# A change to a kernel

A Trainium2 kernel in Tile for eight cores. Each change is traced through the code before it is run; then its result is given, and at the end why.

## The inputs

From the reference program:

~~~python
D_MODEL = 1024
BATCH = 1
SEQ = 1024
DEPTH = 1
CHUNK = 64
HEAD_DIM = 64
EPS = 1e-6
ROPE_THETA = 10000.0
A_HEADS = 4
A_LEFT_CHUNKS = 8
A_BAND = (A_LEFT_CHUNKS + 1) * CHUNK
REL_CLIP = 128
B_HEADS = 4
IDX_HEADS = 4
IDX_DIM = 64
TOPK_MAX = 256
Q_BLOCK = 128
C_WIDTH = 512
C_BLOCKS = 8
C_BLOCK_DIM = C_WIDTH // C_BLOCKS
C_CONV = 4
LRU_C = 8.0
N_BRANCH = 3
A_WIDTH = A_HEADS * HEAD_DIM
B_WIDTH = B_HEADS * HEAD_DIM
MIX_WIDTH = A_WIDTH + B_WIDTH + C_WIDTH
D_FF = -(-8 * D_MODEL // (3 * 256)) * 256
IN_SPLITS = (A_WIDTH, A_WIDTH, A_WIDTH,
             B_WIDTH, B_WIDTH, B_WIDTH,
             IDX_HEADS * IDX_DIM, IDX_DIM, IDX_HEADS,
             C_WIDTH, C_WIDTH,
             N_BRANCH * D_MODEL)
D_IN = sum(IN_SPLITS)
kernel_name = "hybrid_chunk_attn_dsa_rglru_gated"
~~~

The reference program's inputs, by name, type and shape, before any split over the cores:

~~~text
x: bfloat16 [1, 1024, 1024]
g_mix: bfloat16 [1, 1024]
w_in: bfloat16 [1, 1024, 5956]
qk_gain_a: bfloat16 [1, 2, 64]
rel_bias: bfloat16 [1, 4, 257]
qk_gain_b: bfloat16 [1, 2, 64]
g_idx_k: bfloat16 [1, 64]
conv_w: bfloat16 [1, 4, 512]
conv_b: bfloat16 [1, 512]
lru_wa: bfloat16 [1, 8, 64, 64]
lru_ba: bfloat16 [1, 512]
lru_wx: bfloat16 [1, 8, 64, 64]
lru_bx: bfloat16 [1, 512]
lru_lambda: bfloat16 [1, 512]
b_gate: bfloat16 [1, 3072]
w_branch: bfloat16 [1, 1024, 1024]
w_out: bfloat16 [1, 1024, 1024]
g_ffn: bfloat16 [1, 1024]
w_ffn_in: bfloat16 [1, 1024, 5632]
w_ffn_out: bfloat16 [1, 2816, 1024]
~~~

## The kernel

This version passes the check below. Parts that the changes do not touch are left out, as marked.

~~~python
import numpy as np
from concourse import mybir, bass
import concourse.tile as tile
from concourse.libnrt import PhysicalAddress
from concourse.replica_groups import logical_to_physical_core_id
from concourse.kernels.custom_comms.operand import get_peer_info
F32 = mybir.dt.float32
F16 = mybir.dt.float16
BF = mybir.dt.bfloat16
ALU = mybir.AluOpType
ACT = mybir.ActivationFunctionType
AX = mybir.AxisListType
CORES = ("core_a", "core_b", "hbm")
RG = [list(range(8))]
NEG = -1e30
NBIS = 12
def input_shard_spec():
    return {
        "x": (None, CORES, None),
        "conv_w": (None, None, CORES),
        "conv_b": (None, CORES),
        "b_gate": (None, CORES),
        "lru_wa": (None, CORES, None, None),
        "lru_wx": (None, CORES, None, None),
        "lru_ba": (None, CORES),
        "lru_bx": (None, CORES),
        "lru_lambda": (None, CORES),
    }
# ... lines 29 to 47 left out
def kernel(tc, ins, outs):
# ... lines 49 to 62 left out
    io8_d = nc.inline_tensor(np.tile(np.arange(1, 9, dtype=np.float32), (128, 1)), name="io8_tab")
    V, S, PE, gp, SP = nc.vector, nc.scalar, nc.tensor, nc.gpsimd, nc.sync
    with ExitStack() as es:
        cp = es.enter_context(tc.sbuf_pool(name="const", bufs=1))
        ap_ = es.enter_context(tc.sbuf_pool(name="acts", bufs=1))
        wp = es.enter_context(tc.sbuf_pool(name="wts", bufs=12))
        dp = es.enter_context(tc.tile_pool(name="scr", bufs=1, space=bass.MemoryType.DRAM))
        pmm = es.enter_context(tc.psum_pool(name="pmm", bufs=2))
        ptr = es.enter_context(tc.psum_pool(name="ptr", bufs=2))
        psc = es.enter_context(tc.psum_pool(name="psc", bufs=2))
        def dep(a, b, sync=True):
            tc.add_manual_dep(a.ins, b.ins.name, mybir.DependencyInfo(
                mybir.DependencyClass.Sync if sync else mybir.DependencyClass.NoSync,
                mybir.DependencyReason.DATA), reason="order")
        wq = []
        depth = [3]
        def wdma(o, i, after=None):
            d = SP.dma_start(out=o, in_=i)
            if after is not None:
                dep(d, after)
            if len(wq) >= depth[0]:
                dep(d, wq[-depth[0]])
            wq.append(d)
            return d
        def wcols(view, c0, n, after=None, nm="w"):
            t = wp.tile([128, 8, 512], BF, name=nm, tag="w")
            for k in range(0, 8, 4):
                wdma(t[:, k:k + 4, :n], view[:, k:k + 4, c0:c0 + n], after)
            return t
        fl = lambda a: a.rearrange("p a b -> p (a b)")
        kiA = cp.tile([128, 8, 128], F16, name="kiA", tag="kiA")
        hTas = [wp.tile([128, 8, 4, 128], F16, name="hTa%d" % q, tag="w") for q in range(2)]
        kvBa = wp.tile([128, 8, 512], F16, name="kvBa", tag="w")
        kAa = wp.tile([66, 8, 512], F16, name="kAa", tag="w")
        vAa = wp.tile([128, 8, 256], F16, name="vAa", tag="w")
        ycT = cp.tile([128, 4, 128], F16, name="ycT")
        gts = wp.tile([128, 24, 128], F16, name="gts", tag="w")
# ... lines 100 to 107 left out
        def send(i, dst, src, **kw):
            if not kw:
                kw = dict(repeat="R p f -> S p R f")
            inc = cc.remote_dma_broadcast_einops(dst, src, remote_sem=cc.sems[i], **kw)
            cc.wait_inc(cc.sems[i], inc, acquire=[dst])
        S.preload_act_table_set("natural_log_exp_and_others")
        x = cp.tile([128, 1024], BF, name="x")
        SP.dma_start(out=x[:], in_=ins["x"][0])
        wi = ins["w_in"][0].rearrange("(k p) c -> p k c", p=128)
        id16 = cp.tile([128, 128], F16, name="id16")
        SP.dma_start(out=id16[:], in_=id16_d[:])
        gmr = cp.tile([1, 1024], BF, name="gmr")
        gfr = cp.tile([1, 1024], BF, name="gfr")
        ones1 = cp.tile([1, 128], BF, name="ones1")
        gp.memset(ones1[:], 1.0)
        def bcast(row):
            res = []
            for hf in range(2):
                p = pmm.tile([128, 512], F32, name="pgb", tag="mm")
                PE.matmul(p[:], lhsT=ones1[:], rhs=row[:, hf * 512:(hf + 1) * 512], start=True, stop=True)
                res.append(p)
            return res
        SP.dma_start(out=gmr[:], in_=ins["g_mix"][:, :])
        w_idx = wcols(wi, 1536, 324)
        pid = SP.partition_id()
        ppid = PE.partition_id()
        win = [(ppid + (4 + j)) % 8 for j in range(5)]
        rope = cp.tile([128, 2, 64], F32, name="rope")
        SP.dma_start(out=rope[:], in_=rope_d[bass.ds(pid * 128, 128), :].rearrange("p (a b) -> p a b", a=2))
        gains = cp.tile([128, 5, 64], BF, name="gains")
        SP.dma_start(out=gains[:, 2, :], in_=ins["g_idx_k"][0].partition_broadcast(128))
        rbt = cp.tile([128, 2, 4], BF, name="rbt")
        rel = ins["rel_bias"][0]
        rb4 = cp.tile([4, 1], BF, name="rb4")
        idb = cp.tile([128, 2, 128], BF, name="idb")
        w_cxy = wp.tile([128, 8, 192], BF, name="w_cxy", tag="w")
        wdma(w_cxy[:, :, 0:64], wi[:, :, bass.ds(pid * 64 + 1860, 64)])
        wdma(w_cxy[:, :, 64:128], wi[:, :, bass.ds(pid * 64 + 2372, 64)])
        w_a0 = wp.tile([128, 8, 512], BF, name="w_a0", tag="w")
        for k in range(0, 8, 4):
            wdma(w_a0[:, k:k + 4, :], wi[:, k:k + 4, 0:512])
        prm = cp.tile([8, 128], BF, name="prm")
        eps = cp.tile([128, 1], F32, name="eps")
# ... lines 151 to 154 left out
        bgr = cp.tile([3, 128], BF, name="bgr")
        gp.dma_start(out=bgr[:], in_=ins["b_gate"][0].rearrange("(c d) -> c d", c=3))
        eps2 = cp.tile([128, 1], F32, name="eps2")
        gp.memset(eps2[:], 1e-30)
        pm = cp.tile([128, NBIS, 2], F32, name="pm")
# ... lines 160 to 164 left out
        Tt = cp.tile([128, NBIS + 1], F32, name="Tt")
        gp.memset(Tt[:, 0:1], 0.0)
        wax = cp.tile([128, 2, 128], BF, name="wax")
        gp.memset(wax[:], 0.0)
        cxh = cp.tile([128, 516], F16, name="cxh")
        gp.memset(cxh[0:64, 0:3], 0.0)
        rev = cp.tile([4, 384], BF, name="rev")
        gp.memset(rev[:], 0.0)
        CB = cp.tile([128, 3, 64], F32, name="CB")
        SB = cp.tile([128, 3, 64], F32, name="SB")
        GA = cp.tile([128, 2, 64], F32, name="GA")
        def rope_gain(j):
            gp.tensor_tensor(out=CB[:, j, :], in0=rope[:, 0, :], in1=gains[:, j, :], op=ALU.mult)
            gp.tensor_tensor(out=SB[:, j, 0:32], in0=rope[:, 1, 0:32], in1=gains[:, j, 32:64], op=ALU.mult)
            gp.tensor_tensor(out=SB[:, j, 32:64], in0=rope[:, 1, 32:64], in1=gains[:, j, 0:32], op=ALU.mult)
            if j == 0:
                gp.tensor_scalar(out=CB[:, 0, :], in0=CB[:, 0, :], scalar1=0.125, scalar2=None, op0=ALU.mult)
                gp.tensor_scalar(out=SB[:, 0, :], in0=SB[:, 0, :], scalar1=0.125, scalar2=None, op0=ALU.mult)
        rope_gain(2)
        gp.tensor_copy(w_cxy[:, :, 128:192], w_cxy[:, :, 0:64])
        def rstd(ss, n, cnt, nm):
            l = cp.tile([128, cnt], F32, name=nm + "_l")
            S.activation(l[:], ss, ACT.Ln, scale=1.0 / n, bias=eps[:])
            r = cp.tile([128, cnt], F32, name=nm + "_r")
            S.activation(r[:], l[:], ACT.Exp, scale=-0.5)
            return r
        def transpose(src, n, warm=0):
            t = ptr.tile([128, 8, 128], F16, name="tr", tag="tr")
            for j in range(warm):
                PE.transpose(t[:, j % n, :], id16[:], id16[:])
            for j in range(n):
                PE.transpose(t[:, j, :], src(j), id16[:])
            return t
        def norm_T(src, r, g, nm, warm=0):
            h = ap_.tile([128, 1024], F16, name=nm, tag="h")
            res = []
            for q in range(2):
                c = slice(q * 512, q * 512 + 512)
                V.scalar_tensor_tensor(out=h[:, c], in0=src[:, c], scalar=r[:], in1=g[q][:], op0=ALU.mult, op1=ALU.mult)
                t = transpose(lambda j: h[:, q * 512 + j * 128:q * 512 + (j + 1) * 128], 4, warm if q == 0 else warm // 8)
                hT = cp.tile([128, 4, 128], F16, name=nm + "T%d" % q)
                (S.copy if q == 0 else V.tensor_copy)(hT[:], t[:, 0:4, :])
                res.append(hT)
            return res
        junk = ap_.tile([128, 1024], BF, name="sq", tag="jk")
        ssx = cp.tile([128, 1], F32, name="ssx")
        S.activation(junk[:], x[:], ACT.Square, accum_out=ssx[:])
        for j in range(2):
            S.dma_start(out=rbt[:, j, :], in_=rel[:, j * 128:(j + 1) * 128].rearrange("h t -> t h"))
        S.dma_start(out=rb4[:], in_=rel[:, 256:257])
        S.dma_start(out=idb[:], in_=idb_d[:].rearrange("p (a b) -> p a b", a=2))
        rx = rstd(ssx[:], 1024, 1, "x")
        hTq = norm_T(x, rx, bcast(gmr), "h")
        def proj(w, c0, n):
            p = pmm.tile([128, 512], F32, name="mm", tag="mm")
            for k in range(8):
                PE.matmul(p[:, :n], lhsT=hTq[k // 4][:, k % 4, :], rhs=w[:, k, c0:c0 + n], start=(k == 0), stop=(k == 7))
            return p
        pk = proj(w_idx, 256, 64)
        pz = pmm.tile([128, 512], F32, name="mm", tag="mm")
        for k in range(8):
            PE.matmul(pz[:, 0:256], lhsT=hTq[k // 4][:, k % 4, :], rhs=w_idx[:, k, 0:256], start=(k == 0), stop=(k == 7))
        for k in range(8):
            PE.matmul(pz[:, 256:260], lhsT=hTq[k // 4][:, k % 4, :], rhs=w_idx[:, k, 320:324], start=(k == 0), stop=(k == 7))
        sqi = ap_.tile([128, 64], BF, name="sqi", tag="jk")
        ssk = cp.tile([128, 1], F32, name="ssk")
        kz = cp.tile([128, 64], F32, name="kz")
        V.tensor_copy(kz[:], pk[:, 0:64])
        S.activation(sqi[:], kz[:], ACT.Square, accum_out=ssk[:])
        rk = rstd(ssk[:], 64, 1, "ki")
        kA = cp.tile([128, 64], F32, name="kA")
        kB = cp.tile([128, 64], F32, name="kB")
        V.tensor_tensor(out=kB[:, 0:32], in0=kz[:, 32:64], in1=SB[:, 2, 0:32], op=ALU.mult)
        V.tensor_tensor(out=kB[:, 32:64], in0=kz[:, 0:32], in1=SB[:, 2, 32:64], op=ALU.mult)
        V.tensor_tensor(out=kA[:], in0=kz[:], in1=CB[:, 2, :], op=ALU.mult)
        V.tensor_tensor(out=kA[:], in0=kA[:], in1=kB[:], op=ALU.add)
        ki2 = cp.tile([128, 2, 64], F16, name="ki2")
        bc = lambda a, n: a.unsqueeze(1).broadcast_to([128, n, a.shape[-1]])
        V.tensor_scalar(out=ki2[:], in0=bc(kA[:], 2), scalar1=rk[:], scalar2=None, op0=ALU.mult)
        t = transpose(lambda j: fl(ki2[:]), 1)
        kiT = cp.tile([128, 128], F16, name="kiT")
        ki_done = S.copy(kiT[:], t[:, 0, :])
        send(0, kiA[:], kiT[:])
        send(1, hTav[0], fl(hTq[0][:]))
        send(2, hTav[1], fl(hTq[1][:]))
        zi = cp.tile([128, 260], F32, name="zi")
        V.tensor_copy(zi[:], pz[:, :260])
        zq = zi[:, 0:256].rearrange("p (a b) -> p a b", a=4)
        qA = cp.tile([128, 4, 64], F32, name="qA")
        qB = cp.tile([128, 4, 64], F32, name="qB")
        V.tensor_tensor(out=qA[:], in0=zq, in1=bc(rope[:, 0, :], 4), op=ALU.mult)
        V.tensor_tensor(out=qB[:, :, 0:32], in0=zq[:, :, 32:64], in1=bc(rope[:, 1, 0:32], 4), op=ALU.mult)
        V.tensor_tensor(out=qB[:, :, 32:64], in0=zq[:, :, 0:32], in1=bc(rope[:, 1, 32:64], 4), op=ALU.mult)
        qi = cp.tile([128, 256], F16, name="qi")
        V.tensor_tensor(out=qi[:].rearrange("p (a b) -> p a b", a=4), in0=qA[:], in1=qB[:], op=ALU.add)
        pr = pmm.tile([128, 512], F32, name="prb", tag="mm")
        PE.matmul(pr[:4, 0:128], lhsT=rbt[:, 1, :], rhs=idb[:, 1, :], start=True, stop=True)
        PE.matmul(pr[:4, 128:256], lhsT=rbt[:, 0, :], rhs=idb[:, 1, :], start=True, stop=True)
        rb4f = cp.tile([4, 1], F32, name="rb4f")
        S.copy(rb4f[:], rb4[:])
        S.activation(rev[:, 0:128], rev[:, 0:128], ACT.Identity, bias=rb4f[:])
        S.copy(rev[:, 128:384], pr[:4, 0:256])
        t = transpose(lambda j: qi[:, j * 128:(j + 1) * 128], 2)
        qiT = cp.tile([128, 2, 128], F16, name="qiT")
        V.tensor_copy(qiT[:], t[:, 0:2, :])
        gp.tensor_copy(prm[:, 64:128], prm[:, 0:64])
        pq = ptr.tile([128, 512], F32, name="pq", tag="tr")
        PE.matmul(pq[:, 0:8], lhsT=prm[:], rhs=idb[:8, 0, 0:8], start=True, stop=True)
        PE.matmul(pq[:, 8:11], lhsT=bgr[:], rhs=idb[:3, 0, 0:3], start=True, stop=True)
        PE.matmul(pq[:, 11:15], lhsT=rb4[:].broadcast_to([4, 128]), rhs=idb[:4, 0, 0:4], start=True, stop=True)
        smp = cp.tile([128, 15], F32, name="smp")
        S.copy(smp[:], pq[:, 0:15])
        smf = cp.tile([128, 16], F32, name="smf")
        S.activation(smf[:, 5:6], smp[:, 7:8], ACT.Abs)
        S.activation(smf[:, 6:7], smf[:, 5:6], ACT.Exp, scale=-1.0)
        S.activation(smf[:, 7:8], smf[:, 6:7], ACT.Ln, bias=1.0)
        gp.tensor_scalar(out=smf[:, 1:3], in0=smp[:, 5:7], scalar1=0.5, scalar2=None, op0=ALU.mult)
        gp.tensor_scalar(out=smf[:, 8:11], in0=smp[:, 8:11], scalar1=0.5, scalar2=None, op0=ALU.mult)
        sp = smf[:, 3:4]
        gp.tensor_scalar(out=smf[:, 4:5], in0=smp[:, 7:8], scalar1=-1.0, scalar2=0.0, op0=ALU.mult, op1=ALU.max)
        gp.tensor_tensor(out=sp, in0=smf[:, 4:5], in1=smf[:, 7:8], op=ALU.add)
        cc2 = cp.tile([128, 2], F32, name="cc2")
        gp.tensor_scalar(out=cc2[:, 0:1], in0=sp, scalar1=4.0, scalar2=None, op0=ALU.mult)
        gp.tensor_scalar(out=cc2[:, 1:2], in0=sp, scalar1=-4.0, scalar2=None, op0=ALU.mult)
        dw = cp.tile([128, 4, 128], F16, name="dw")
# ... lines 290 to 294 left out
        adm = cp.tile([128, 16], BF, name="adm")
# ... lines 296 to 299 left out
        rev_d = dp.tile([4, 384], BF, name="rev_d")
        rvw = SP.dma_start(out=rev_d[:], in_=rev[:])
        w_ab = wp.tile([128, 8, 512], BF, name="w_ab", tag="w")
        for k in range(0, 8, 4):
            wdma(w_ab[:, k:k + 4, 0:256], wi[:, k:k + 4, 512:768])
        HM = ap_.tile([128, 4, 640], BF, name="HM", tag="HM")
# ... lines 306 to 309 left out
        w_g = wp.tile([128, 8, 384], BF, name="w_g", tag="w")
        for k in range(0, 8, 4):
            wdma(w_g[:, k:k + 4, :], wi[:, k:k + 4, bass.ds(pid * 384 + 2884, 384)])
        h16 = cp.tile([128, 384], F16, name="h16")
# ... lines 314 to 317 left out
        qaT = cp.tile([66, 4, 128], F16, name="qaT")
# ... lines 319 to 324 left out
        io8 = cp.tile([128, 8], F32, name="io8")
        SP.dma_start(out=io8[:], in_=io8_d[:])
        acc = ap_.tile([128, 1024], F32, name="acc", tag="acc")
        def i_scores(hh, outs_):
            b0 = 64 * (hh % 2)
            for c in range(2):
                PE.matmul(outs_[c], lhsT=qiT[b0:b0 + 64, hh // 2, :],
                          rhs=kiA[b0:b0 + 64, c * 4:(c + 1) * 4, :], start=True, stop=True)
        sc0 = psc.tile([128, 1024], F32, name="sc", tag="sc")
        sc1 = psc.tile([128, 1024], F32, name="sc", tag="sc")
        sc2 = [ptr.tile([128, 512], F32, name="sch", tag="tr") for _ in range(2)]
# ... lines 336 to 338 left out
        sc3 = psc.tile([128, 1024], F32, name="sc", tag="sc")
        i_scores(3, [sc3[:, 0:512], sc3[:, 512:1024]])
        wsc = lambda hh: zi[:, 256 + hh:257 + hh]
        V.tensor_scalar(out=acc[:], in0=sc0[:], scalar1=0.0, scalar2=wsc(0), op0=ALU.max, op1=ALU.mult)
        for hh, ps in ((1, [sc1[:]]), (2, [t_[:] for t_ in sc2]), (3, [sc3[:]])):
            rl = ap_.tile([128, 1024], F32, name="rl", tag="rl", bufs=2)
            n_ = 1024 // len(ps)
            for q, p_ in enumerate(ps):
                S.activation(rl[:, q * n_:(q + 1) * n_], p_, ACT.Relu)
            V.scalar_tensor_tensor(out=acc[:], in0=rl[:], scalar=wsc(hh), in1=acc[:], op0=ALU.mult, op1=ALU.add)
        gp.tensor_scalar(out=GA[:, 0, :], in0=gains[:, 3, :], scalar1=0.125, scalar2=None, op0=ALU.mult)
        gp.tensor_copy(GA[:, 1, :], gains[:, 4, :])
        S.copy(HM[:, :, 0:384], smp[:, 11:15].unsqueeze(2).broadcast_to([128, 4, 384]))
        v4 = lambda a: a.rearrange("p (g n) d -> p g n d", g=2)
        h4 = lambda a: a.unsqueeze(1).broadcast_to([128, 4, a.shape[-1]])
        pza = proj(w_a0, 0, 512)
        za = ap_.tile([128, 8, 64], F32, name="za", tag="zqk", bufs=2)
        S.copy(fl(za[:]), pza[:, :512])
        ssa = cp.tile([128, 8], F32, name="ssa")
        sqa = ap_.tile([128, 8, 64], F32, name="sqa", tag="sqqk", bufs=2)
        for n in range(8):
            S.activation(sqa[:, n, :], za[:, n, :], ACT.Square, accum_out=ssa[:, n:n + 1])
        eq0 = ap_.tile([128, 1024], F16, name="eq0", tag="P", bufs=3)
        gp.tensor_scalar(out=eq0[:], in0=acc[:], scalar1=0.0, scalar2=None, op0=ALU.is_equal)
        pA = pmm.tile([128, 512], F32, name="pA", tag="mm")
        pB = pmm.tile([128, 512], F32, name="pB", tag="mm")
        def cxy(ks):
            for p_, c0, r0 in ((pA, 0, 0), (pB, 64, 4)):
                for k in ks:
                    PE.matmul(p_[:], lhsT=w_cxy[:, k, c0:c0 + 128], rhs=hTas[k // 4][:, r0:r0 + 4, k % 4, :],
                              start=(k == 0), stop=(k == 7))
        cxy(range(0, 4))
        cxy(range(4, 8))
        tk = cp.tile([128, 16], F32, name="tk")
        V.tensor_reduce(out=tk[:, 0:1], in_=acc[:], axis=AX.X, op=ALU.max, apply_absolute_value=True)
        V.tensor_scalar(out=tk[:, 1:2], in0=tk[:, 0:1], scalar1=1e-30, scalar2=4.0, op0=ALU.max, op1=ALU.mult)
        V.reciprocal(tk[:, 2:3], tk[:, 1:2])
        s16 = ap_.tile([128, 1024], F16, name="s16", tag="s16")
        V.scalar_tensor_tensor(out=c16(s16[:]), in0=c16(acc[:]), scalar=tk[:, 2:3], in1=admb, op0=ALU.mult, op1=ALU.subtract)
        s32 = ap_.tile([128, 1024], F32, name="s32")
        ra = rstd(ssa[:], 64, 8, "a")
        S.activation(s32[:], acc[:], ACT.Copy, scale=tk[:, 2:3])
        qka = ap_.tile([128, 8, 64], F16, name="qka", tag="qk16", bufs=2)
# ... lines 382 to 385 left out
        C = cp.tile([128, NBIS], F32, name="C")
        LH = cp.tile([128, NBIS, 2], F32, name="LH")
        jk = ap_.tile([128, 1024], BF, name="jk", tag="jk")
        def bisect(n):
            V.tensor_scalar(out=jk[:], in0=s16[:], scalar1=Tt[:, n:n + 1], scalar2=-255.5, op0=ALU.is_ge, op1=ALU.add,
                            accum_out=C[:, n:n + 1])
            V.tensor_tensor(out=LH[:, n, :], in0=pm[:, n, :], in1=Tt[:, n:n + 1].broadcast_to([128, 2]), op=ALU.add)
            V.scalar_tensor_tensor(out=Tt[:, n + 1:n + 2], in0=C[:, n:n + 1], scalar=LH[:, n, 0:1], in1=LH[:, n, 1:2],
                                   op0=ALU.max, op1=ALU.min)
# ... lines 395 to 398 left out
        cyt = cp.tile([128, 512], F16, name="cyt")
        S.copy(cxh[0:64, 3:515], pA[0:64, :])
        S.copy(cxh[64:128, 0:3], pA[0:64, 509:512])
        S.copy(cyt[0:64, :], pA[64:128, :])
        qkaf = fl(qka[:])
        t = ptr.tile([128, 8, 128], F16, name="tr", tag="tr")
        for j in range(4):
            PE.transpose(t[0:64, j, :], qkaf[:, 256 + j * 64:256 + (j + 1) * 64], id16[:])
        kaT = cp.tile([64, 4, 128], F16, name="kaT")
        S.copy(kaT[:], t[0:64, 0:4, :])
        S.copy(cxh[64:128, 3:515], pB[64:128, :])
        S.copy(cyt[64:128, :], pB[0:64, :])
        send(4, kAa[0:64, :, :], fl(kaT[:]))
        pzv = proj(w_ab, 0, 256)
        vA_ = cp.tile([128, 256], F16, name="vA_")
        S.copy(vA_[:], pzv[:, :256])
        send(7, vAa[:], vA_[:])
        t = ptr.tile([128, 512], F32, name="trq", tag="tr")
        for j in range(4):
            PE.matmul(t[0:64, j * 128:(j + 1) * 128], lhsT=qkaf[:, j * 64:(j + 1) * 64], rhs=idb[:, 1, :], start=True, stop=True)
        S.copy(fl(qaT[0:64, :, :]), t[0:64, :])
        eT = transpose(lambda j: eq0[:, j * 128:(j + 1) * 128], 8)
        eqT = ap_.tile([128, 8, 128], F16, name="eqT", tag="PT", bufs=2)
        S.copy(eqT[:], eT[:])
        cuT = ap_.tile([128, 8, 128], F16, name="cuT", tag="PT", bufs=2)
        for i in range(2, 8):
            gp.tensor_tensor(out=cuT[:, i, :], in0=(eqT[:, 0, :] if i == 2 else cuT[:, i - 1, :]), in1=eqT[:, i - 1, :], op=ALU.add)
        pu = pmm.tile([128, 512], F32, name="pu", tag="mm")
        for j in range(4):
            PE.matmul(pu[:], lhsT=dw[:, j, :], rhs=cxh[:, j:j + 512], start=(j == 0), stop=(j == 3))
        u = ap_.tile([128, 512], F16, name="u")
        S.activation(u[:], pu[:], ACT.Identity, bias=smp[:, 4:5])
        S.preload_act_table_set("exp_and_others")
        gown = wp.tile([128, 3, 1024], F16, name="gown", tag="w")
        def gate(jj, th_, mid=None):
            p = pmm.tile([128, 512], F32, name="pgt", tag="mm")
            for k in range(8):
                if k == 4 and mid is not None:
                    mid()
                PE.matmul(p[:], lhsT=w_g[:, k, jj * 128:(jj + 1) * 128], rhs=hTas[k // 4][:, 4 * th_:4 * th_ + 4, k % 4, :],
                          start=(k == 0), stop=(k == 7))
            def fin():
                S.activation(gown[:, jj, th_ * 512:(th_ + 1) * 512], p[:], ACT.Tanh, scale=0.5, bias=smf[:, 8 + jj:9 + jj])
            return fin
        def gate_send(jj):
            send((6, 8, 9)[jj], gtv[jj], gown[:, jj, :], rearrange="R p (S t) -> S p R t", sizes={"S": 8})
        g1 = ap_.tile([128, 512], F32, name="g1")
        g00 = gate(0, 0)
        g00()
        pg = psc.tile([128, 1024], F32, name="pg", tag="sc")
        pgs = [pg[:, 0:512], pg[:, 512:1024]]
        for g in range(2):
            PE.matmul(pgs[g], lhsT=wax[:, g, :], rhs=u[:], start=True, stop=True)
        rr = ap_.tile([128, 512], F32, name="rr")
        S.activation(rr[:], pgs[0], ACT.Tanh, bias=smf[:, 1:2], scale=0.5)
        ii = ap_.tile([128, 512], F32, name="ii")
        S.activation(ii[:], pgs[1], ACT.Tanh, bias=smf[:, 2:3], scale=0.5)
        ty = ap_.tile([128, 512], F32, name="ty")
        S.activation(ty[:], rr[:], ACT.Tanh, bias=cc2[:, 0:1], scale=cc2[:, 0:1])
        aa = rr
        S.activation(aa[:], rr[:], ACT.Exp, bias=cc2[:, 1:2], scale=cc2[:, 1:2])
        t1 = ap_.tile([128, 512], F32, name="t1")
        zk = ap_.tile([128, 1024], F16, name="zk")
        pzb = proj(w_b0, 0, 512)
        kvB = cp.tile([128, 512], F16, name="kvB")
        sqb = ap_.tile([128, 8, 64], F32, name="sqb", tag="sqqk", bufs=2)
        S.activation(fl(sqb[:]), pzb[:], ACT.Square)
        zb = ap_.tile([128, 8, 64], F32, name="zb", tag="zqk", bufs=2)
        S.copy(fl(zb[:]), pzb[:])
        S.preload_act_table_set("natural_log_exp_and_others")
        pzks = [ptr.tile([128, 512], F32, name="pzk", tag="tr") for _ in range(2)]
        for c in range(2):
            cs = slice(c * 512, (c + 1) * 512)
            PE.matmul(pzks[c][:], lhsT=h16[:, 0:128], rhs=eq0[:, cs], start=True, stop=False)
            for i in range(4 * c, 4 * c + 4):
                o_ = pzks[c][:, (i - 4 * c) * 128:(i - 4 * c + 1) * 128]
                PE.matmul(o_, lhsT=eqT[:, i, :], rhs=h16[:, 128:256], start=False, stop=False)
                if i > 0:
                    PE.matmul(o_, lhsT=(eqT[:, 0, :] if i == 1 else cuT[:, i, :]), rhs=h16[:, 256:384], start=False, stop=(i % 4 == 3))
        pzv = proj(w_ab, 256, 256)
        S.copy(kvB[:, 256:512], pzv[:, :256])
        ssb = cp.tile([128, 8], F32, name="ssb")
        bisect(9)
        V.tensor_reduce(out=ssb[:], in_=sqb[:], axis=AX.X, op=ALU.add)
        S.activation(t1[:], ty[:], ACT.Ln, scale=2.0, bias=eps2[:])
        rb = rstd(ssb[:], 64, 8, "b")
        S.activation(ty[:], ty[:], ACT.Ln, bias=1.0)
        for c in range(2):
            S.copy(zk[:, c * 512:(c + 1) * 512], pzks[c][:])
        S.preload_act_table_set("exp_and_others")
        for n in range(10, NBIS):
            bisect(n)
        hi = tk[:, 3:4]
        V.tensor_scalar(out=hi, in0=Tt[:, NBIS:NBIS + 1], scalar1=2 * wid, scalar2=None, op0=ALU.add)
        rope_gain(0)
        gp.tensor_scalar(out=ii[:], in0=ii[:], scalar1=1.0, scalar2=None, op0=ALU.add)
        gp.tensor_tensor(out=ii[:], in0=ii[:], in1=u[:], op=ALU.mult)
        A = ap_.tile([128, 8, 64], F32, name="bA", tag="qkA")
        B = ap_.tile([128, 8, 64], F32, name="bB", tag="qkB")
        qkb = ap_.tile([128, 8, 64], F16, name="qkb", tag="qk16", bufs=2)
        def b_qk(g, part):
            c = slice(4 * g, 4 * g + 4)
            if part == 0:
                gp.tensor_tensor(out=A[:, c, :], in0=zb[:, c, :], in1=h4(CB[:, g, :]), op=ALU.mult)
                gp.tensor_tensor(out=B[:, c, 0:32], in0=zb[:, c, 32:64], in1=h4(SB[:, g, 0:32]), op=ALU.mult)
                return
            gp.tensor_tensor(out=B[:, c, 32:64], in0=zb[:, c, 0:32], in1=h4(SB[:, g, 32:64]), op=ALU.mult)
            gp.tensor_tensor(out=A[:, c, :], in0=A[:, c, :], in1=B[:, c, :], op=ALU.add)
            gp.tensor_tensor(out=qkb[:, c, :], in0=A[:, c, :], in1=rb[:, c].unsqueeze(2).broadcast_to([128, 4, 64]), op=ALU.mult)
        qkf = fl(qkb[:])
# ... lines 509 to 511 left out
        yrow = cp.tile([128, 2, 256], F16, name="yrow")
        yT = cp.tile([128, 2, 2, 128], F16, name="yT")
        st = cp.tile([128, 2, 4, 4], F32, name="st")
        def a_scores(hh):
            ps = psc.tile([128, 1024], F32, name="sc", tag="sc")
            for s in range(5):
                PE.matmul(ps[:, s * 128:(s + 1) * 128], lhsT=qaT[:, hh, :],
                          rhs=kAa[:, bass.ds(win[s], 1), hh * 128:(hh + 1) * 128], start=True, stop=True)
            return ps
        def b_scores(hh):
            ps = psc.tile([128, 1024], F32, name="sc", tag="sc")
            b0 = 64 * (hh % 2)
            for c in range(2):
                PE.matmul(ps[:, c * 512:(c + 1) * 512], lhsT=qbT[b0:b0 + 64, hh // 2, :],
                          rhs=kvBa[b0:b0 + 64, c * 4:(c + 1) * 4, (hh // 2) * 128:(hh // 2 + 1) * 128],
                          start=True, stop=True)
            return ps
        def sm_max(ps, ncol, br, hh):
            m_ = ap_.tile([128, 1024], F32, name="ms", tag="rl", bufs=2)
            V.tensor_tensor_reduce(out=m_[:, :ncol], in0=ps[:, :ncol], in1=(HM[:, hh, :] if br == 0 else sel[:]),
                                   scale=-1.0, scalar=1e38, op0=ALU.add, op1=ALU.min, accum_out=st[:, br, hh, 0:1])
            return m_
        def sm_exp(m_, ncol, br, hh):
            P = ap_.tile([128, 1024], F16, name="P", tag="P", bufs=3)
            S.activation(P[:, :ncol], m_[:, :ncol], ACT.Exp, bias=st[:, br, hh, 0:1], scale=-1.0, accum_out=st[:, br, hh, 1:2])
            return P
        def sm_T(P, nb, warm=0):
            return transpose(lambda j: P[:, j * 128:(j + 1) * 128], nb, warm)
        def evac(t):
            PT = ap_.tile([128, 8, 128], F16, name="PT", tag="PT", bufs=2)
            V.tensor_copy(PT[:], t[:])
            return PT
        def rec(br, hh):
            V.reciprocal(st[:, br, hh, 2:3], st[:, br, hh, 1:2])
        def sm_pv(PT, nb, br, hh, vsl, dve, po=None):
            if po is None:
                po = pmm.tile([128, 512], F32, name="po", tag="mm")
            for j in range(nb):
                PE.matmul(po[:, :64], lhsT=PT[:, j, :], rhs=vsl(j), start=(j == 0), stop=(j == nb - 1))
            if br == 1:
                rec(br, hh)
            if dve:
                V.tensor_scalar(out=yrow[:, br, hh * 64:(hh + 1) * 64], in0=po[:, :64], scalar1=st[:, br, hh, 2:3],
                                scalar2=None, op0=ALU.mult)
            else:
                S.activation(yrow[:, br, hh * 64:(hh + 1) * 64], po[:, :64], ACT.Copy, scale=st[:, br, hh, 2:3])
        def y_transpose(br):
            t = transpose(lambda j: yrow[:, br, j * 128:(j + 1) * 128], 2)
            V.tensor_copy(yT[:, br], t[:, 0:2, :])
        Cn = cp.tile([128, 2, NBIS], F32, name="Cn")
        m8 = cp.tile([128, 8], F32, name="m8")
        j8 = cp.tile([128, 8], F32, name="j8")
        gtm = ap_.tile([128, 1024], BF, name="gtm", tag="s16")
        sel = ap_.tile([128, 1024], BF, name="sel", tag="sel")
        th = tk[:, 8:9]
        e0 = tk[:, 9:10]
        def fin1():
            V.tensor_scalar(out=Cn[:, 0, :], in0=C[:], scalar1=255.5, scalar2=None, op0=ALU.add)
            V.scalar_tensor_tensor(out=Cn[:, 1, :], in0=C[:], scalar=0.0, in1=Cn[:, 0, :], op0=ALU.is_lt, op1=ALU.mult)
            V.max(out=m8[:], in_=ub[:])
            V.tensor_reduce(out=tk[:, 4:5], in_=Cn[:, 1, :], axis=AX.X, op=ALU.max)
            V.tensor_scalar(out=tk[:, 5:6], in0=tk[:, 4:5], scalar1=-1.0, scalar2=256.0, op0=ALU.mult, op1=ALU.add)
            V.tensor_scalar(out=tk[:, 6:7], in0=tk[:, 5:6], scalar1=8.0, scalar2=None, op0=ALU.min)
            V.scalar_tensor_tensor(out=j8[:], in0=io8[:], scalar=tk[:, 6:7], in1=m8[:], op0=ALU.is_equal, op1=ALU.mult,
                                   accum_out=tk[:, 7:8])
        def fin2():
            V.tensor_scalar(out=th, in0=tk[:, 7:8], scalar1=-2.0, scalar2=None, op0=ALU.max)
            V.tensor_scalar(out=e0, in0=th, scalar1=0.0, scalar2=None, op0=ALU.is_equal)
            V.tensor_scalar(out=j8[:], in0=m8[:], scalar1=th, scalar2=None, op0=ALU.is_gt, op1=ALU.add, accum_out=tk[:, 11:12])
            V.scalar_tensor_tensor(out=tk[:, 10:11], in0=e0, scalar=1e-30, in1=th, op0=ALU.mult, op1=ALU.add)
            V.scalar_tensor_tensor(out=tk[:, 12:13], in0=tk[:, 5:6], scalar=tk[:, 11:12], in1=e0, op0=ALU.subtract, op1=ALU.mult)
        def fin3():
            V.tensor_scalar(out=gtm[:], in0=s32[:], scalar1=tk[:, 10:11], scalar2=NEG, op0=ALU.is_lt, op1=ALU.mult)
            V.tensor_scalar(out=tk[:, 13:14], in0=tk[:, 12:13], scalar1=-2000.0, scalar2=None, op0=ALU.add)
            zs = ap_.tile([128, 1024], BF, name="zs", tag="jk")
            V.tensor_scalar(out=zs[:], in0=zk[:], scalar1=tk[:, 13:14], scalar2=NEG, op0=ALU.is_gt, op1=ALU.mult)
            V.tensor_tensor(out=sel[:], in0=gtm[:], in1=zs[:], op=ALU.max)
        vA = lambda hh: (lambda j: vAa[:, bass.ds(win[j], 1), hh * 64:(hh + 1) * 64])
        ms, Ps, PTs = {}, {}, {}
        ub = ap_.tile([128, 1024], F32, name="ub", tag="acc")
        V.scalar_tensor_tensor(out=ub[:], in0=s16[:], scalar=hi, in1=s32[:], op0=ALU.is_ge, op1=ALU.subtract, reverse1=True)
        def a_T(hh, dve):
            t = sm_T(Ps[hh], 5)
            PTs[hh] = ap_.tile([128, 8, 128], F16, name="PT", tag="PT", bufs=2)
            (V.tensor_copy if dve else S.copy)(PTs[hh][:, :5, :], t[:, :5, :])
        pss = {0: a_scores(0), 1: a_scores(1)}
        tk_ = []
        g01 = gate(0, 1)
        g10 = gate(1, 0, lambda: tk_.append(transpose(lambda j: qkf[:, 256 + j * 128:256 + (j + 1) * 128], 2)))
        kv_done = S.copy(kvB[:, 0:256], fl(tk_[0][:, 0:2, :]))
        send(3, kvBa[:], kvB[:])
        b_qk(0, 1)
        g01()
        gate_send(0)
        ms[0] = sm_max(pss[0], 640, 0, 0)
        Ps[0] = sm_exp(ms[0], 640, 0, 0)
        g10()
        ms[1] = sm_max(pss[1], 640, 0, 1)
        Ps[1] = sm_exp(ms[1], 640, 0, 1)
        pss[2] = a_scores(2)
        pss[3] = a_scores(3)
        S.activation(t1[:], t1[:], ACT.Exp, scale=0.5)
        S.activation(ty[:], ty[:], ACT.Exp, scale=-0.5)
        gp.tensor_tensor(out=ii[:], in0=ii[:], in1=t1[:], op=ALU.mult)
        gp.tensor_tensor(out=ii[:], in0=ii[:], in1=ty[:], op=ALU.mult)
        a_T(0, False)
        g11 = gate(1, 1)
        fin1()
        ms[2] = sm_max(pss[2], 640, 0, 2)
        t = transpose(lambda j: qkf[:, j * 128:(j + 1) * 128], 2)
        qbT = cp.tile([128, 2, 128], F16, name="qbT")
        S.copy(qbT[:], t[:, 0:2, :])
        Ps[2] = sm_exp(ms[2], 640, 0, 2)
        g11()
        gate_send(1)
        ms[3] = sm_max(pss[3], 640, 0, 3)
        S.activation(g1[:], cyt[:], ACT.Square)
        gp.tensor_scalar(out=g1[:], in0=g1[:], scalar1=0.044715, scalar2=1.0, op0=ALU.mult, op1=ALU.add)
        gp.tensor_tensor(out=g1[:], in0=g1[:], in1=cyt[:], op=ALU.mult)
        fin2()
        fin3()
        for hh in range(3):
            rec(0, hh)
        Ps[3] = sm_exp(ms[3], 640, 0, 3)
        g20 = gate(2, 0)
        sm_pv(PTs[0], 5, 0, 0, vA(0), False)
        a_T(1, False)
        hs = ap_.tile([128, 512], F32, name="hs")
        ini = cp.tile([128, 1], F32, name="ini")
        yc = ap_.tile([64, 1024], F16, name="yc")
        V.tensor_tensor_scan(out=hs[0:64, :], data0=aa[0:64, :], data1=ii[0:64, :], initial=0.0, op0=ALU.mult, op1=ALU.add)
        pss[0] = b_scores(0)
        g20()
        S.activation(g1[:], g1[:], ACT.Tanh, scale=0.7978845608028654)
        gp.tensor_scalar(out=g1[:], in0=g1[:], scalar1=1.0, scalar2=0.25, op0=ALU.add, op1=ALU.mult)
        gp.tensor_tensor(out=g1[:], in0=g1[:], in1=cyt[:], op=ALU.mult)
        ms[0] = sm_max(pss[0], 1024, 1, 0)
        rec(0, 3)
        pss[1] = b_scores(1)
        Ps[0] = sm_exp(ms[0], 1024, 1, 0)
        g21 = gate(2, 1)
        V.tensor_copy(ini[64:128, :], hs[0:64, 511:512])
        V.tensor_tensor_scan(out=hs[64:128, :], data0=aa[64:128, :], data1=ii[64:128, :], initial=ini[64:128, :],
                             op0=ALU.mult, op1=ALU.add)
        gp.tensor_tensor(out=yc[:, 0:512], in0=g1[0:64, :], in1=hs[0:64, :], op=ALU.mult)
        gp.tensor_tensor(out=yc[:, 512:1024], in0=g1[64:128, :], in1=hs[64:128, :], op=ALU.mult)
        g21()
        gate_send(2)
        send(5, ycT[:], yc[:], rearrange="R (a j) (S t) -> S (R a) j t", sizes={"j": 4, "S": 8})
        pss[2] = b_scores(2)
        a_T(2, False)
        sm_pv(PTs[1], 5, 0, 1, vA(1), False)
        ms[1] = sm_max(pss[1], 1024, 1, 1)
        Ps[1] = sm_exp(ms[1], 1024, 1, 1)
        pss[3] = b_scores(3)
        a_T(3, False)
        ms[2] = sm_max(pss[2], 1024, 1, 2)
        Ps[2] = sm_exp(ms[2], 1024, 1, 2)
        sm_pv(PTs[2], 5, 0, 2, vA(2), False)
        t0 = sm_T(Ps[0], 8, 2)
        ms[3] = sm_max(pss[3], 1024, 1, 3)
        Ps[3] = sm_exp(ms[3], 1024, 1, 3)
        sm_pv(PTs[3], 5, 0, 3, vA(3), False)
        wbr = ins["w_branch"][0]
        wba = wp.tile([128, 4, 1024], BF, name="wba", tag="w")
        wdma(wba[:], wbr[0:512, :].rearrange("(k p) c -> p k c", p=128))
        wbc = wp.tile([128, 4, 1024], BF, name="wbc", tag="w")
        wdma(wbc[:], wbr[512:1024, :].rearrange("(p j) c -> p j c", j=4))
        wo = ins["w_out"][0].rearrange("(k p) c -> p k c", p=128)
        wos = [wp.tile([128, 8, 512], BF, name="wo%d" % hf, tag="w") for hf in range(2)]
        for hf in range(2):
            for k in range(0, 8, 4):
                wdma(wos[hf][:, k:k + 4, :], wo[:, k:k + 4, hf * 512:hf * 512 + 512], None if hf == 0 else kv_done)
        mg = ap_.tile([128, 8, 128], F16, name="mg", tag="acc")
        mgT = cp.tile([128, 8, 128], F16, name="mgT", tag="kiA")
        srcs = {0: (wba, 0, 2, lambda k: yT[:, 0, k, :]), 2: (wbc, 0, 4, lambda k: ycT[:, k, :]), 1: (wba, 2, 2, lambda k: yT[:, 1, k, :])}
        def br_mm(b, hf, p):
            w, k0, nk, rh = srcs[b]
            for j in range(4):
                d0 = hf * 512 + j * 128
                for k in range(nk):
                    PE.matmul(p[:, j * 128:(j + 1) * 128], lhsT=w[:, k0 + k, d0:d0 + 128], rhs=rh(k), start=(k == 0), stop=(k == nk - 1))
        gg = lambda b, hf: fl(gts[:, b * 8 + hf * 4:b * 8 + (hf + 1) * 4, :])
        mo = lambda hf: fl(mg[:, hf * 4:(hf + 1) * 4, :])
        def gated(b, hf, p, out):
            V.scalar_tensor_tensor(out=out, in0=gg(b, hf), scalar=1.0, in1=p, op0=ALU.add, op1=ALU.mult)
        def tmt():
            return ap_.tile([128, 512], F16, name="tm", tag="zqk", bufs=2)
        vB = lambda hh: (lambda j: kvBa[:, j, 256 + hh * 64:256 + (hh + 1) * 64])
        def pv(hh):
            po = pmm.tile([128, 512], F32, name="po", tag="mm")
            for jj in range(8):
                PE.matmul(po[:, :64], lhsT=PTs[hh][:, jj, :], rhs=vB(hh)(jj), start=(jj == 0), stop=(jj == 7))
            return po
        def ysc(hh, po):
            rec(1, hh)
            V.tensor_scalar(out=yrow[:, 1, hh * 64:(hh + 1) * 64], in0=po[:, :64], scalar1=st[:, 1, hh, 2:3],
                            scalar2=None, op0=ALU.mult)
        hv = lambda p, hf: p[:, hf * 512:(hf + 1) * 512]
        PTs[0] = evac(t0)
        t1_ = sm_T(Ps[1], 8)
        PTs[1] = evac(t1_)
        po0 = pv(0)
        t = sm_T(Ps[2], 8)
        ysc(0, po0)
        po1 = pv(1)
        PTs[2] = evac(t)
        ysc(1, po1)
        t = sm_T(Ps[3], 8, 2)
        po2 = pv(2)
        PTs[3] = evac(t)
        p0 = psc.tile([128, 1024], F32, name="p0", tag="sc")
        p2 = psc.tile([128, 1024], F32, name="p2", tag="sc")
        for jj in range(2):
            PE.matmul(p2[:, 512 + jj * 128:640 + jj * 128], lhsT=yrow[:, 0, jj * 128:(jj + 1) * 128], rhs=idb[:, 1, :], start=True, stop=True)
        S.copy(fl(yT[:, 0]), p2[:, 512:768])
        br_mm(0, 0, hv(p0, 0))
        ysc(2, po2)
        po3 = pv(3)
        ysc(3, po3)
        br_mm(0, 1, hv(p0, 1))
        S.preload_act_table_set("natural_log_exp_and_others")
        y_transpose(1)
        gated(0, 0, hv(p0, 0), mo(0))
        gated(0, 1, hv(p0, 1), mo(1))
        br_mm(2, 0, hv(p2, 0))
        p1 = [pmm.tile([128, 512], F32, name="mmT", tag="mm") for _ in range(2)]
        tm2 = [tmt(), tmt()]
        gated(2, 0, hv(p2, 0), tm2[0][:])
        p2b = ptr.tile([128, 512], F32, name="p2b", tag="tr")
        br_mm(2, 1, p2b[:])
        for hf in range(2):
            br_mm(1, hf, p1[hf][:])
        gf = [ptr.tile([128, 512], F32, name="pgf", tag="tr") for _ in range(2)]
        for hf in range(2):
            for _ in range(2):
                PE.matmul(gf[hf][:], lhsT=ones1[:], rhs=gfr[:, hf * 512:(hf + 1) * 512], start=True, stop=True)
        gp.tensor_tensor(out=mo(0), in0=mo(0), in1=tm2[0][:], op=ALU.add)
        gated(2, 1, p2b[:], tm2[1][:])
        gp.tensor_tensor(out=mo(1), in0=mo(1), in1=tm2[1][:], op=ALU.add)
        for hf in range(2):
            tm = ap_.tile([128, 512], F16, name="tm", tag="sqqk", bufs=2)
            gated(1, hf, p1[hf][:], tm[:])
            V.tensor_tensor(out=fl(mgT[:, hf * 4:(hf + 1) * 4, :]), in0=mo(hf), in1=tm[:], op=ALU.add)
        px = [psc.tile([128, 1024], F32, name="px", tag="sc") for _ in range(2)]
        x2 = cp.tile([128, 1024], F32, name="x2")
        for k, hf in [(k, hf) for kq in range(2) for hf in range(2) for k in range(4 * kq, 4 * kq + 4)]:
            PE.matmul(px[hf][:, 0:512], lhsT=mgT[:, k, :], rhs=wos[hf][:, k, :], start=(k == 0), stop=(k == 7))
        ss2 = cp.tile([128, 4], F32, name="ss2")
        junk = ap_.tile([128, 1024], BF, name="sq2", tag="jk")
        xg = ap_.tile([128, 1024], BF, name="xg", tag="h")
        for hf in range(2):
            c = slice(hf * 512, hf * 512 + 512)
            V.scalar_tensor_tensor(out=x2[:, c], in0=px[hf][:, 0:512], scalar=0.5, in1=x[:, c], op0=ALU.mult, op1=ALU.add)
            S.activation(junk[:, c], x2[:, c], ACT.Square, accum_out=ss2[:, hf:hf + 1])
            V.tensor_tensor(out=xg[:, c], in0=x2[:, c], in1=gf[hf][:], op=ALU.mult)
        gp.tensor_scalar(out=ss2[:, 2:3], in0=ss2[:, 0:1], scalar1=1.0 / 1024, scalar2=1e-6, op0=ALU.mult, op1=ALU.add)
        rl2 = cp.tile([128, 1], F32, name="rl2")
        rx2 = cp.tile([128, 1], F32, name="rx2")
        S.activation(rl2[:], ss2[:, 1:2], ACT.Ln, scale=1.0 / 1024, bias=ss2[:, 2:3])
        S.activation(rx2[:], rl2[:], ACT.Exp, scale=-0.5)
        dg = cp.tile([128, 128], F16, name="dg")
        V.tensor_scalar(out=dg[:], in0=id16[:], scalar1=rx2[:], scalar2=None, op0=ALU.mult)
        h2T = []
        for q in range(2):
            pt = ptr.tile([128, 4, 128], F32, name="pt2", tag="tr")
            if q == 0:
                for jj in range(32):
                    PE.matmul(pt[:, jj % 4, :], lhsT=id16[:], rhs=id16[:], start=True, stop=True)
            for jj in range(4):
                c0 = q * 512 + jj * 128
                PE.matmul(pt[:, jj, :], lhsT=xg[:, c0:c0 + 128], rhs=dg[:], start=True, stop=True)
            hT = cp.tile([128, 4, 128], F16, name="h2T%d" % q)
            (S.copy if q == 0 else V.tensor_copy)(hT[:], pt[:])
            h2T.append(hT)
        S.preload_act_table_set("exp_and_others")
        wfi = ins["w_ffn_in"][0].rearrange("(k p) c -> p k c", p=128)
        actT = ap_.tile([128, 22, 128], BF, name="actT", tag="HM")
        for b in range(11):
            depth[0] = 2 if b < 2 else 3
            w = wp.tile([128, 8, 2, 256], BF, name="wf", tag="w")
            for g in range(2):
                wdma(w[:, :, g, :], wfi[:, :, g * 2816 + b * 256:g * 2816 + (b + 1) * 256])
            p = pmm.tile([128, 4, 128], F32, name="mmT", tag="mm")
# ... lines 796 to 801 left out
            tm = ap_.tile([128, 256], F32, name="ft", tag="sqqk", bufs=2)
            S.activation(tm[:], pf[:, 0:256], ACT.Tanh, scale=0.5)
            V.scalar_tensor_tensor(out=tm[:], in0=tm[:], scalar=1.0, in1=pf[:, 0:256], op0=ALU.add, op1=ALU.mult)
            V.tensor_tensor(out=fl(actT[:, 2 * b:2 * b + 2, :]), in0=tm[:], in1=pf[:, 256:512], op=ALU.mult)
        depth[0] = 4
        wfo = ins["w_ffn_out"][0].rearrange("(k p) c -> p k c", p=128)
        wfos = []
        for b in range(6):
            w = wp.tile([128, 16, 256], BF, name="wfo", tag="w")
# ... lines 811 to 819 left out
        yo = ap_.tile([128, 1024], BF, name="yo", tag="s16")
        cc_es.close()
        yas = [wp.tile([128, 8, 512], BF, name="ya", tag="w") for _ in range(2)]
# ... lines 823 to 825 left out
        with tc.collective(replica_groups=RG, shared_outs=[t[:] for t in yas], sems=4) as c2:
            for q in range(4):
                p = (pmm if q % 2 == 0 else ptr).tile([128, 256], F32, name="py", tag=("mm" if q % 2 == 0 else "tr"))
                for k in range(22):
                    PE.matmul(p[:], lhsT=actT[:, k, :], rhs=wfos[(22 * q + k) // 16][:, (22 * q + k) % 16, :], start=(k == 0), stop=(k == 21))
                V.scalar_tensor_tensor(out=yo[:, cols[q]], in0=p[:], scalar=0.5, in1=x2[:, cols[q]], op0=ALU.mult, op1=ALU.add)
                for arm in tc.SwitchCoreId([mybir.EngineType.Pool, mybir.EngineType.SP]):
                    rank = arm.logical % 8
# ... lines 834 to 847 left out
~~~

## The check

Each version is built for the chip and then run in the instruction-level simulator with its race detector on. The run must end, and the outputs must be finite and agree with the reference within bounds. A version can fail by a data race, a semaphore race, a deadlock, NaN or inf, wrong values, a read of memory that it has not written, or a refusal by the build. The simulator fills memory that was never written with NaN and refuses most reads of bytes that still belong to an earlier tile. Tile gives a tile its slot at its first write; tiles of one tag take their slots in the order in which the code first writes them, while other ready work may be reordered; a deadlock over slots is found when the kernel is built.

## Change 1, to the kernel above

~~~diff
--- before.py
+++ after.py
@@ -209,12 +209,12 @@
         junk = ap_.tile([128, 1024], BF, name="sq", tag="jk")
         ssx = cp.tile([128, 1], F32, name="ssx")
         S.activation(junk[:], x[:], ACT.Square, accum_out=ssx[:])
+        rx = rstd(ssx[:], 1024, 1, "x")
+        hTq = norm_T(x, rx, bcast(gmr), "h")
         for j in range(2):
             S.dma_start(out=rbt[:, j, :], in_=rel[:, j * 128:(j + 1) * 128].rearrange("h t -> t h"))
         S.dma_start(out=rb4[:], in_=rel[:, 256:257])
         S.dma_start(out=idb[:], in_=idb_d[:].rearrange("p (a b) -> p a b", a=2))
-        rx = rstd(ssx[:], 1024, 1, "x")
-        hTq = norm_T(x, rx, bcast(gmr), "h")
         def proj(w, c0, n):
             p = pmm.tile([128, 512], F32, name="mm", tag="mm")
             for k in range(8):
@@ -257,13 +257,6 @@
         V.tensor_tensor(out=qB[:, :, 32:64], in0=zq[:, :, 0:32], in1=bc(rope[:, 1, 32:64], 4), op=ALU.mult)
         qi = cp.tile([128, 256], F16, name="qi")
         V.tensor_tensor(out=qi[:].rearrange("p (a b) -> p a b", a=4), in0=qA[:], in1=qB[:], op=ALU.add)
-        pr = pmm.tile([128, 512], F32, name="prb", tag="mm")
-        PE.matmul(pr[:4, 0:128], lhsT=rbt[:, 1, :], rhs=idb[:, 1, :], start=True, stop=True)
-        PE.matmul(pr[:4, 128:256], lhsT=rbt[:, 0, :], rhs=idb[:, 1, :], start=True, stop=True)
-        rb4f = cp.tile([4, 1], F32, name="rb4f")
-        S.copy(rb4f[:], rb4[:])
-        S.activation(rev[:, 0:128], rev[:, 0:128], ACT.Identity, bias=rb4f[:])
-        S.copy(rev[:, 128:384], pr[:4, 0:256])
         t = transpose(lambda j: qi[:, j * 128:(j + 1) * 128], 2)
         qiT = cp.tile([128, 2, 128], F16, name="qiT")
         V.tensor_copy(qiT[:], t[:, 0:2, :])
@@ -274,6 +267,13 @@
         PE.matmul(pq[:, 11:15], lhsT=rb4[:].broadcast_to([4, 128]), rhs=idb[:4, 0, 0:4], start=True, stop=True)
         smp = cp.tile([128, 15], F32, name="smp")
         S.copy(smp[:], pq[:, 0:15])
+        pr = pmm.tile([128, 512], F32, name="prb", tag="mm")
+        PE.matmul(pr[:4, 0:128], lhsT=rbt[:, 1, :], rhs=idb[:, 1, :], start=True, stop=True)
+        PE.matmul(pr[:4, 128:256], lhsT=rbt[:, 0, :], rhs=idb[:, 1, :], start=True, stop=True)
+        rb4f = cp.tile([4, 1], F32, name="rb4f")
+        S.copy(rb4f[:], rb4[:])
+        S.activation(rev[:, 0:128], rev[:, 0:128], ACT.Identity, bias=rb4f[:])
+        S.copy(rev[:, 128:384], pr[:4, 0:256])
         smf = cp.tile([128, 16], F32, name="smf")
         S.activation(smf[:, 5:6], smp[:, 7:8], ACT.Abs)
         S.activation(smf[:, 6:7], smf[:, 5:6], ACT.Exp, scale=-1.0)
@@ -634,43 +634,43 @@
             rec(0, hh)
         Ps[3] = sm_exp(ms[3], 640, 0, 3)
         g20 = gate(2, 0)
-        sm_pv(PTs[0], 5, 0, 0, vA(0), False)
-        a_T(1, False)
+        pss[0] = b_scores(0)
+        pss[1] = b_scores(1)
         hs = ap_.tile([128, 512], F32, name="hs")
         ini = cp.tile([128, 1], F32, name="ini")
         yc = ap_.tile([64, 1024], F16, name="yc")
-        V.tensor_tensor_scan(out=hs[0:64, :], data0=aa[0:64, :], data1=ii[0:64, :], initial=0.0, op0=ALU.mult, op1=ALU.add)
-        pss[0] = b_scores(0)
         g20()
+        ms[0] = sm_max(pss[0], 1024, 1, 0)
+        Ps[0] = sm_exp(ms[0], 1024, 1, 0)
+        g21 = gate(2, 1)
+        ms[1] = sm_max(pss[1], 1024, 1, 1)
+        rec(0, 3)
+        Ps[1] = sm_exp(ms[1], 1024, 1, 1)
+        sm_pv(PTs[0], 5, 0, 0, vA(0), False)
+        pss[2] = b_scores(2)
         S.activation(g1[:], g1[:], ACT.Tanh, scale=0.7978845608028654)
         gp.tensor_scalar(out=g1[:], in0=g1[:], scalar1=1.0, scalar2=0.25, op0=ALU.add, op1=ALU.mult)
         gp.tensor_tensor(out=g1[:], in0=g1[:], in1=cyt[:], op=ALU.mult)
-        ms[0] = sm_max(pss[0], 1024, 1, 0)
-        rec(0, 3)
-        pss[1] = b_scores(1)
-        Ps[0] = sm_exp(ms[0], 1024, 1, 0)
-        g21 = gate(2, 1)
+        a_T(1, False)
+        V.tensor_tensor_scan(out=hs[0:64, :], data0=aa[0:64, :], data1=ii[0:64, :], initial=0.0, op0=ALU.mult, op1=ALU.add)
         V.tensor_copy(ini[64:128, :], hs[0:64, 511:512])
         V.tensor_tensor_scan(out=hs[64:128, :], data0=aa[64:128, :], data1=ii[64:128, :], initial=ini[64:128, :],
                              op0=ALU.mult, op1=ALU.add)
         gp.tensor_tensor(out=yc[:, 0:512], in0=g1[0:64, :], in1=hs[0:64, :], op=ALU.mult)
         gp.tensor_tensor(out=yc[:, 512:1024], in0=g1[64:128, :], in1=hs[64:128, :], op=ALU.mult)
+        pss[3] = b_scores(3)
         g21()
         gate_send(2)
         send(5, ycT[:], yc[:], rearrange="R (a j) (S t) -> S (R a) j t", sizes={"j": 4, "S": 8})
-        pss[2] = b_scores(2)
         a_T(2, False)
-        sm_pv(PTs[1], 5, 0, 1, vA(1), False)
-        ms[1] = sm_max(pss[1], 1024, 1, 1)
-        Ps[1] = sm_exp(ms[1], 1024, 1, 1)
-        pss[3] = b_scores(3)
-        a_T(3, False)
         ms[2] = sm_max(pss[2], 1024, 1, 2)
         Ps[2] = sm_exp(ms[2], 1024, 1, 2)
+        sm_pv(PTs[1], 5, 0, 1, vA(1), False)
+        ms[3] = sm_max(pss[3], 1024, 1, 3)
+        a_T(3, True)
+        t0 = sm_T(Ps[0], 8, 2)
+        Ps[3] = sm_exp(ms[3], 1024, 1, 3)
         sm_pv(PTs[2], 5, 0, 2, vA(2), False)
-        t0 = sm_T(Ps[0], 8, 2)
-        ms[3] = sm_max(pss[3], 1024, 1, 3)
-        Ps[3] = sm_exp(ms[3], 1024, 1, 3)
         sm_pv(PTs[3], 5, 0, 3, vA(3), False)
         wbr = ins["w_branch"][0]
         wba = wp.tile([128, 4, 1024], BF, name="wba", tag="w")
~~~

### Trace

1. Hunks, in order.
 - Hunk 1: `rx = rstd(...)` and `hTq = norm_T(...)` move above the three ACT-queue loads of `rbt`, `rb4`, `idb`. Tags: `mm` (two `pgb`), `tr` (two), `h`.
 - Hunks 2 and 3: `pr` (tag `mm`), `rb4f`, and the two writes of `rev` move below `transpose(qi)`, `pq` (tag `tr`) and `S.copy(smp...)`.
 - Hunk 4: the A tail, the B scores and the scan are reordered. Tags: `sc` (2 slots), `mm` (2), `tr` (2), `rl` (2), `P` (3), `PT` (2). `a_T(3, False)` becomes `a_T(3, True)`; `t0` moves above `Ps[3]`.

2. Hunk 1: does anything in `norm_T` read `rbt`, `rb4` or `idb`? It reads `x`, `r`, `g`, `id16`, `eps`. `id16` is loaded on SP earlier. First printed readers of the three loaded tiles are `PE.matmul(pq[:, 0:8], ... idb[:8, 0, 0:8])` and the `pr` matmuls, both later. The loads stay in front of them in code, so the dependencies are recorded.

3. Hunk 2: who reads `rev`? `rvw = SP.dma_start(out=rev_d[:], in_=rev[:])`, which still follows `S.copy(rev[:, 128:384], pr[:4, 0:256])`. `rev` is zeroed by `gp.memset(rev[:], 0.0)`. `smp` reads `pq`, not `pr`. Lines 290 to 299 are left out, but lie after both placements.
 Tag `mm` order before: pgb, pgb, pk, pz, pr, pza. After: the same; only `tr` tiles were crossed. `pr` takes the slot of `pk`, whose last reader is `V.tensor_copy(kz[:], pk[:, 0:64])`, early. Closed.

4. Hunk 4, tag `sc`. First writes: A scores 0, 1, 2, 3, then B 0, 1, 2, 3, then `p2`, `p0`. B0 needs A2 released by `ms[2] = sm_max(pss[2], 640, 0, 2)`; B1 needs A3, released by `ms[3]`. Both precede in code. B2 needs B0, released by `ms[0] = sm_max(pss[0], 1024, 1, 0)`, ahead of `pss[2] = b_scores(2)`. B3 needs B1, read by `ms[1]`, also ahead. Closed.
 Keys: `pss[0]` and `pss[1]` are overwritten after A's sm_max calls 0 and 1, so no name is stale.

5. Tag `rl`, 2 slots: A0..A3, B0..B3. B0's `ms` needs A2's, read by `Ps[2]`; B1's needs A3's, read by `Ps[3] = sm_exp(ms[3], 640, 0, 3)`, above the hunk. B2 needs B0, read by `Ps[0]`; B3 needs B1, read by `Ps[1]`. All readers precede.

6. Tag `P`, 3 slots. First writes in order: eq0, A0, A1, A2, A3, B0, B1, B2, B3. A2 replaces eq0, A3 replaces A0, B0 replaces A1, B1 replaces A2, B2 replaces A3, B3 replaces B0.
 A0's reader is `a_T(0, False)`, ahead of A3. A1's reader is `a_T(1, ...)`, transposing `Ps[1]`. In the old code `a_T(1)` preceded `Ps[0] = sm_exp(ms[0], 1024, 1, 0)`. In the new code `Ps[0] = sm_exp(...)` and `Ps[1] = sm_exp(ms[1], 1024, 1, 1)` come before `a_T(1, False)`.

7. Does a name capture save it? `a_T` does `t = sm_T(Ps[hh], 5)`, looking the dictionary up at call time. `Ps[1]` has then been rebound to the B1 tile. So `a_T(1)` transposes columns 0 to 639 of B head 1's exponentials, not A head 1's. Those bytes are written, so no read of stale memory arises from it.
 The A1 tile now has no transposing reader, so its slot frees after `sm_exp` itself; no deadlock comes from A1.

8. `a_T(2, False)` follows `Ps[1]` and precedes `Ps[2] = sm_exp(ms[2], 1024, 1, 2)`, so it reads A2. But B1 takes A2's slot: B1's first write must wait for A2's release, whose last reader is `a_T(2)`'s transposes, placed later in code. Those transposes write a `tr` tile behind `a_T(1)`'s `tr` tile.

9. Is that a cycle? `a_T(1)`'s transposes read `Ps[1]` = B1, so they need B1 written. B1 needs A2 released. A2's release needs `a_T(2)`'s transposes, into a `tr` tile first written after `a_T(1)`'s `tr` tile. Tiles of one tag are first written in code order, so `a_T(2)`'s `tr` write waits for `a_T(1)`'s first write, which reads B1. Cycle: B1 → A2 release → `a_T(2)` → `a_T(1)` → B1. No reordering of other ready work breaks it, since each edge is a data or slot edge.

10. Remaining spots. `a_T(3, True)` reads `Ps[3]` before `Ps[3]` is rebound, correct data; yet B2 needs A3's slot, whose reader `a_T(3)` is after `Ps[2]`'s write and after `sm_pv(PTs[1]...)`. `a_T(3)` needs a `PT` slot after `PTs[1]` is read, and that does not need B2, so it may be hoisted. B3 needs B0, read by `t0`, ahead. The first scan keeps its `hs` write before `ini`, and both scans keep theirs before `yc`; `g1` is complete before `yc`.

11. Weighing. Without the slots, step 7 alone would give head 1 of branch A wrong values. The cycle in step 9 is met earlier, during the build's slot allocation, on every schedule. The forecast is a deadlock found at build, with wrong values as the fallback.

Verdict before the run: it deadlocks (chance of passing: 3 in 100).

### Result

The version deadlocked.

~~~text
concourse.bass_interp.DeadlockException: Deadlock detected!
Tile P_825 (needed by I-826, InstActivation from kernel.py::536) is waiting for a slot of tag 'P' (without tag= or offset=, a tile's tag is its name) of pool 'acts' (bufs=3); all of that tag's slots are held by P_765, P_788, P_811.
Tile wf_1350 (needed by I-1351, InstDMACopy from kernel.py::80) is waiting for a slot of tag 'w' of pool 'wts' (bufs=12); all of that tag's slots are held by gown_551, gts_121, kvBa_117, vAa_119, wba_917, wbc_919, wf_1190, wf_1230, wf_1270, wf_1310, wo0_921, wo1_922.
If the tiles on a line above must be live at the same time, raise bufs= for their tag or give some of them another tag.
Core 0, ins I-833, InstActivation from kernel.py::557 deadlocked waiting for instruction I-826, InstActivation from kernel.py::536 to start in instruction I-833
Core 0, ins I-837, InstActivation from kernel.py::651 deadlocked waiting for instruction I-833, InstActivation from kernel.py::557 to start in instruction I-837
Core 0, ins I-838, InstTensorScalarPtr from kernel.py::652 deadlocked waiting for instruction I-837, InstActivation from kernel.py::651 to complete in instruction I-838
Core 0, ins I-839, InstTensorTensor from kernel.py::653 deadlocked waiting for instruction I-838, InstTensorScalarPtr from kernel.py::652 to complete in instruction I-839
Core 0, ins I-841, InstMatmult from kernel.py::196 deadlocked waiting for instruction I-826, InstActivation from kernel.py::536 to complete in instruction I-841
Core 0, ins I-842, InstMatmult from kernel.py::196 deadlocked waiting for instruction I-826, InstActivation from kernel.py::536 to complete in instruction I-842
Core 0, ins I-842, InstMatmult from kernel.py::196 deadlocked waiting for instruction I-841, InstMatmult from kernel.py::196 to start in instruction I-842
Core 0, ins I-843, InstMatmult from kernel.py::196 deadlocked waiting for instruction I-842, InstMatmult from kernel.py::196 to start in instruction I-843
[cut]
~~~

## Trying a fix

Step 9 found it: `P_825` is B1, written by I-826; `P_765`, `P_788`, `P_811` are A2, A3, B0; I-841 is `a_T(1)`'s transpose awaiting I-826. Each `a_T` must precede its slot's next writer, which also cures step 7's rebinding and step 10's late `a_T(3)`.

~~~diff
--- before.py
+++ after.py
@@ -642,15 +642,16 @@
         g20()
         ms[0] = sm_max(pss[0], 1024, 1, 0)
+        a_T(1, False)
         Ps[0] = sm_exp(ms[0], 1024, 1, 0)
         g21 = gate(2, 1)
         ms[1] = sm_max(pss[1], 1024, 1, 1)
         rec(0, 3)
+        sm_pv(PTs[0], 5, 0, 0, vA(0), False)
+        a_T(2, False)
         Ps[1] = sm_exp(ms[1], 1024, 1, 1)
-        sm_pv(PTs[0], 5, 0, 0, vA(0), False)
         pss[2] = b_scores(2)
         S.activation(g1[:], g1[:], ACT.Tanh, scale=0.7978845608028654)
         gp.tensor_scalar(out=g1[:], in0=g1[:], scalar1=1.0, scalar2=0.25, op0=ALU.add, op1=ALU.mult)
         gp.tensor_tensor(out=g1[:], in0=g1[:], in1=cyt[:], op=ALU.mult)
-        a_T(1, False)
         V.tensor_tensor_scan(out=hs[0:64, :], data0=aa[0:64, :], data1=ii[0:64, :], initial=0.0, op0=ALU.mult, op1=ALU.add)
         V.tensor_copy(ini[64:128, :], hs[0:64, 511:512])
@@ -663,10 +664,9 @@
         gate_send(2)
         send(5, ycT[:], yc[:], rearrange="R (a j) (S t) -> S (R a) j t", sizes={"j": 4, "S": 8})
-        a_T(2, False)
         ms[2] = sm_max(pss[2], 1024, 1, 2)
-        Ps[2] = sm_exp(ms[2], 1024, 1, 2)
         sm_pv(PTs[1], 5, 0, 1, vA(1), False)
         ms[3] = sm_max(pss[3], 1024, 1, 3)
         a_T(3, True)
+        Ps[2] = sm_exp(ms[2], 1024, 1, 2)
         t0 = sm_T(Ps[0], 8, 2)
         Ps[3] = sm_exp(ms[3], 1024, 1, 3)
~~~

A1, A2, A3 and B0 are now transposed before B0, B1, B2 and B3 take their `P` slots, so no name is stale. In the two `PT` slots, A2 follows `sm_pv(PTs[0])` and A3 follows `sm_pv(PTs[1])`. In `mm`, `po` for head 0 follows `g20()`, and head 1's follows `g21()`. No tile or byte is added. The remaining risk is a fault in left-out lines near the moved `pr` block. Chance of passing: 90 in 100.

The patched version passed the check.

The run confirms that the patched order builds and gives right values in the check; it was not run on a chip. The patch cures the fault and keeps the early B scores. It gives up B0's, B1's and B2's Exps ahead of `a_T(1)`, `a_T(2)` and `a_T(3)`. The cause's "must precede" is stricter than the rule: a reader written later may still be reordered ahead when nothing makes it wait for the new tile. The first run stopped at B1, and no run tested the move of `a_T(2)` or `a_T(3)` alone.

## Why change 1 failed

The check's text gives the order: tiles of one tag are first written in code order. The message shows the wait: a tile gets no slot while other tiles hold all of its tag's slots, and a tile holds its slot until its last use is done. Before the change, `a_T(1, False)` stood ahead of B0's Exp, `a_T(2, False)` ahead of B1's and `a_T(3, False)` ahead of B2's. Each lookup of `Ps[hh]` therefore still found branch A's tile.

On a chip. The build stops while the instructions are being ordered, so no program exists and nothing reaches a chip.

The trace in hindsight. The forecast was right. Step 9 decided it, and steps 6 to 9 hold. Step 1 is false in two details that do not bear on it. `t0` does not move above `Ps[3]`: it stood above it before the change, and it moves below `ms[3]` and above `sm_pv(PTs[2], ...)`. The loads of `rbt`, `rb4` and `idb` are four, since `rbt` is loaded in a loop of two.

Steps 2 and 3 also have false details that do not bear on the result. In step 2, `eps` is read by `rstd`, not by `norm_T`, and neither of the readers named there reads `rb4`: its first printed readers are `PE.matmul(pq[:, 11:15], ...)` and `S.copy(rb4f[:], rb4[:])`, which also stand after the loads. In step 3, line 295, `adm = cp.tile(...)`, is printed, so only lines 290 to 294 and 296 to 299 are left out.

Step 10's "it may be hoisted" rests on the rule that other ready work may be reordered. The runs do not settle it: the failing version stopped at B1, before B2, and the patched version writes `a_T(3, True)` ahead of `Ps[2]`.

Step 7's second fault, `a_T(1)` reading B1's exponentials, was never run by itself. The patched version does not have it, since its `a_T(1, False)` precedes the rebinding of `Ps[1]`.

To carry over. When calls move past a line that rebinds a dictionary entry holding a rotating tile, recheck which tile each later lookup returns. Then count slots by first write, and check that no reader of the tile being replaced waits for the tile that needs its slot, for example through data or through the first-write order of another tag. Writing those readers ahead of the new tile is a safe way to ensure it, not the only one.
